# A change to a kernel

A Trainium2 kernel in raw Bass. Each change is traced through the code before it is run; then its result is given, and at the end why.

## The inputs

From the reference program:

~~~python
D_MODEL = 1024
BATCH = 1
SEQ = 512
DEPTH = 2
N_MIXERS = 2
RMS_EPS = 1e-6
ROPE_THETA = 10000.0
NEG_INF = -1e30
N_NSA_LAYERS = (DEPTH + 1) // 2
N_MLA_LAYERS = DEPTH // 2
NSA_HEADS = 16
NSA_HEAD_DIM = D_MODEL // NSA_HEADS
NSA_KV_GROUPS = 4
NSA_HEADS_PER_GROUP = NSA_HEADS // NSA_KV_GROUPS
CMP_LEN = 32
CMP_STRIDE = 16
CMP_CHUNKS = CMP_LEN // CMP_STRIDE
CMP_HIDDEN = 128
SEL_LEN = 64
SEL_RATIO = SEL_LEN // CMP_STRIDE
SEL_TOPK = 16
SEL_FORCE = 1e4
WINDOW = 512
NSA_Q_BLOCK = 64
NSA_Q_DIM = NSA_HEADS * NSA_HEAD_DIM
NSA_KV_DIM = NSA_KV_GROUPS * NSA_HEAD_DIM
NSA_IN_DIM = NSA_Q_DIM + 6 * NSA_KV_DIM + 3 * NSA_HEADS
MLA_HEADS = 8
MLA_NOPE_DIM = 128
MLA_ROPE_DIM = 64
MLA_V_DIM = 128
MLA_Q_LORA = 256
MLA_KV_LORA = 256
MLA_IN_DIM = MLA_Q_LORA + MLA_KV_LORA + MLA_ROPE_DIM
ATTN_Q_BLOCK = 128
MOE_GROUPS = 8
MOE_EXPERTS_PER_GROUP = 8
MOE_EXPERTS = MOE_GROUPS * MOE_EXPERTS_PER_GROUP
MOE_TOP_K = 2
MOE_FF = 256
MOE_BLOCK = 128
~~~

The reference program's inputs, by name, type and shape:

~~~text
x: float32 [1, 512, 1024]
norm_mix: float32 [2, 1024]
norm_ffn: float32 [2, 1024]
nsa_w_in: float32 [1, 1024, 2608]
nsa_cmp_pos: float32 [1, 2, 32, 64]
nsa_cmp_w1: float32 [1, 2, 2048, 128]
nsa_cmp_w2: float32 [1, 2, 128, 64]
nsa_q_norm: float32 [1, 64]
nsa_k_norm: float32 [1, 3, 64]
nsa_w_out: float32 [1, 1024, 1024]
mla_w_in: float32 [1, 1024, 576]
mla_q_lat_norm: float32 [1, 256]
mla_kv_lat_norm: float32 [1, 256]
mla_w_uq: float32 [1, 256, 1536]
mla_w_ukv: float32 [1, 256, 2048]
mla_q_nope_norm: float32 [1, 128]
mla_q_rope_norm: float32 [1, 64]
mla_k_nope_norm: float32 [1, 128]
mla_k_rope_norm: float32 [1, 64]
mla_w_out: float32 [1, 1024, 1024]
moe_w_group: float32 [2, 1024, 8]
moe_b_group: float32 [2, 8]
moe_w_expert: float32 [2, 1024, 64]
moe_b_expert: float32 [2, 64]
moe_w_gate: float32 [2, 64, 1024, 256]
moe_w_up: float32 [2, 64, 1024, 256]
moe_w_down: float32 [2, 64, 256, 1024]
~~~

## The kernel

This version passes the check below. Parts that the changes do not touch are left out, as marked.

~~~python
from contextlib import ExitStack
import numpy as np
import concourse.bass as bass
from concourse import mybir
F32 = mybir.dt.float32
I32 = mybir.dt.int32
BF16 = mybir.dt.bfloat16
U32 = mybir.dt.uint32
ALU = mybir.AluOpType
ACT = mybir.ActivationFunctionType
AX = mybir.AxisListType.X
P = 128
D = 1024
S = 512
TILES = S // P
KD = D // P
# ... lines 17 to 21 left out
EXPERTS = GROUPS * PER_GROUP
ROUTER = GROUPS + EXPERTS
TOPK = 2
FF = 256
ROWS = S * TOPK
CHUNKS = ROWS // P
BLOCK = 64
SLOTS = 4
# ... lines 30 to 33 left out
DH = 64
# ... lines 35 to 37 left out
CMP_SLOTS = 32
# ... lines 39 to 48 left out
NOPE = 128
ROPE = 64
QK = NOPE + ROPE
VDIM = 128
LORA = 256
# ... lines 54 to 58 left out
MLA_SCALE = QK ** -0.5
class Chain:
    def __init__(self, engine, semaphore):
        self.engine, self.semaphore, self.count, self.turn = engine, semaphore, 0, None
# ... lines 63 to 70 left out
        self.turn, self.each, self.before = turn, each, self.count
    def leave(self, turns):
        assert self.count - self.before == self.each, (self.count - self.before, self.each)
        self.turn = None
        self.count = self.before + turns * self.each
    def mark(self, instruction):
        self.count = self.count + 1
        instruction.then_inc(self.semaphore, 1)
    def join(self):
        self.engine.wait_ge(self.semaphore, self.value())
def build(nc, a, out, stages):
    with ExitStack() as ctx:
        def sb(name, shape, dt=F32):
            return ctx.enter_context(nc.sbuf_tensor("sb_" + name, shape, dt))
        def sem(name):
            return ctx.enter_context(nc.semaphore(name))
        ps = ctx.enter_context(nc.psum_tensor("ps", [P, 8, 512], F32))
# ... lines 88 to 93 left out
        ident = sb("ident", [P, P])
        minus_half = sb("minus_half", [P, 1])
        ring = sb("ring", [P, SLOTS, 3, KD * FF])
        xsT = sb("xsT", [P, KD, ROWS + BLOCK])
# ... lines 98 to 101 left out
        y_sb = sb("y_sb", [P, 2, 512])
# ... lines 103 to 126 left out
        pos = sb("pos", [P, TOPK, TILES])
        pos_u = sb("pos_u", [P, TOPK * TILES], U32)
        wt = sb("wt", [P, TOPK, TILES])
        count = sb("count", [P, 6, EXPERTS])
# ... lines 131 to 140 left out
        def xs_in(c):
            rows = hT[:, :, :].rearrange("p k n -> p (k n)") if c < CHUNKS // 2 else h[:, :, :].rearrange("p t n -> p (t n)")
            return rows[:, c % (CHUNKS // 2) * D:(c % (CHUNKS // 2) + 1) * D]
# ... lines 144 to 146 left out
        sorted_space = xsT[:, :, :].rearrange("p k n -> p (k n)")
        low_hot = sorted_space[:, 0:8 * P].rearrange("p (c n) -> p c n", c=TOPK * TILES)
        high_hot = sorted_space[:, 8 * P:8 * P + 64].rearrange("p (c n) -> p c n", c=TOPK * TILES)
        pos_low = sb("pos_low", [P, TOPK * TILES], U32)
        pos_high = sb("pos_high", [P, TOPK * TILES], U32)
        col_no = sb("col_no", [P, P])
# ... lines 153 to 160 stand in the diff
        scratch = xsT[:, :, :].rearrange("p k n -> p (k n)")
        h_space = h[:, :, :].rearrange("p t n -> p (t n)")
        hT_space = hT[:, :, :].rearrange("p k n -> p (k n)")
        tri = sb("tri", [P, P])
        turn = sb("turn", [P, 2, TILES, ROPE])
        def cut(space, at, *shape):
            size = int(np.prod(shape))
            v = space[:, at:at + size]
            if len(shape) == 2:
                v = v.rearrange("p (a b) -> p a b", a=shape[0])
            if len(shape) == 3:
                v = v.rearrange("p (a b c) -> p a b c", a=shape[0], b=shape[1])
            return v, at + size
        mla_gain = sb("mla_gain", [P, 2 * LORA + 2 * QK])
        mean_sq = sb("mean_sq", [P, 3, TILES])
        w_uq, at = cut(work, 0, 2, HEADS * QK)
        w_ukv, at = cut(work, at, 2, HEADS * KV_HEAD)
        m_probs, end = cut(work, 0, 4, 2, S)
        m_probsT, end = cut(work, end, 2, 2, S)
        assert end <= at
        qnT, at = cut(work, at, HEADS, S)
        knT, at = cut(work, at, HEADS, S)
        qrT, at = cut(work, at, MLA_PAIRS, S)
        krT, at = cut(work, at, S)
        assert at <= (SLOTS - 1) * 3 * KD * FF
        v_mla, _ = cut(h_space, 0, TILES, D)
        mla_w_out, _ = cut(scratch, 0, KD, D)
        cT, at = cut(scratch, 0, 4, S)
        c_rows, at = cut(scratch, at, 2, MLA_IN)
        kr_one, at = cut(scratch, at, TILES, ROPE)
# ... lines 191 to 204 stand in the diff
        w_in, _ = cut(slot0, 0, KD, MLA_IN)
        half_space = block_flat
        w_kv, _ = cut(slot0, 0, KD, KV_GROUPS * 2 * DH)
        w_odd, at = cut(slot0, 0, KD, GROUP_IN)
        qn_T, at = cut(slot0, at, 2, 2, S)
        last_normed, at = cut(slot0, 0, NORMED)
        last_rotated, at = cut(slot0, at, 4, P)
        last_first, at = cut(slot0, at, NORMED)
        last_second, at = cut(slot0, at, NORMED)
        assert at <= KD * GROUP_IN
        w_even, at = cut(scratch, 0, KD, GROUP_IN)
        cmp_w1, at = cut(scratch, at, CMP_LEN, CMP_HIDDEN)
        nsa_w_out, _ = cut(scratch, 0, KD, D)
        cmp_mask, at = cut(scratch, at, 2, TILES, CMP_SLOTS)
        k_blocks, at = cut(scratch, at, KV_GROUPS, 2 * CMP_SLOTS)
        qk_T, at = cut(work, 0, KV_GROUPS, 4, S)
        v_all, at = cut(work, at, TILES, KV_GROUPS, 2 * DH)
        cmp_PT, at = cut(work, at, KV_GROUPS, S)
        n_probs, early = cut(work, at, 4, 2, S)
        n_probsT, late = cut(work, early, 2, 2, S)
        kc_T, at = cut(work, at, KV_GROUPS + 1, S)
        normed, at = cut(work, at, 2, NORMED)
        rotated, at = cut(work, at, 4, P)
        assert at <= early
        rope_first, at = cut(work, early, NORMED)
        rope_second, at = cut(work, at, NORMED)
        nsa_gain, at = cut(work, at, SHARE + 3, DH)
        cmp_w2, at = cut(work, at, 2, DH)
        w_gates, at = cut(work, at, KD, GATES)
        assert at <= late
        cos_t, at = cut(h_space, 0, TILES, SHARE + 2, DH)
        sin_t, at = cut(h_space, at, TILES, SHARE + 2, DH)
        row_sq, at = cut(h_space, at, NORMED)
        gates, at = cut(h_space, at, TILES, GATES)
        cmp_probs, at = cut(half_space, 0, TILES * SHARE, CMP_SLOTS)
        gates_T, _ = cut(half_space, 0, S)
        cmp_p4 = cmp_probs.rearrange("p (t r) n -> p t r n", t=TILES)
        hidden, at = cut(half_space, at, 2, KV_GROUPS * CMP_SLOTS)
        k_cmp, at = cut(half_space, at, 2, DH)
        v_blocks, at = cut(y_flat, 0, KV_GROUPS, 2, P)
# ... lines 245 to 288 left out
        n_scaled = sem("n_scaled")
        n_turned = sem("n_turned")
# ... lines 291 to 296 stand in the diff
        mla_up_loaded = sem("mla_up_loaded")
        out_loaded = sem("out_loaded")
# ... lines 299 to 317 left out
        x_ready = sem("x_ready")
# ... lines 319 to 336 left out
        pos_ready = sem("pos_ready")
# ... lines 338 to 343 left out
        weights_loaded = [sem(f"weights_loaded{i}") for i in range(SLOTS)]
        block_ready = sem("block_ready")
        up_done = sem("up_done")
        silu_done = sem("silu_done")
# ... lines 348 to 350 left out
        down_done = sem("down_done")
        y_ready = sem("y_ready")
        y_written = [sem(f"y_written{u}") for u in range(2)]
        y_seen = sem("y_seen")
        extra_sent = sem("extra_sent")
        extra_made = sem("extra_made")
        ex = [{n: sem(f"extra{l}_{n}") for n in
               ("loaded", "block", "up", "silu", "hid", "turned", "hidT", "down", "y", "written")}
# ... lines 359 to 361 left out
        OUT_PARTS = 2 * TILES
        UP_BANKS = (0, 3)
# ... lines 364 to 372 stand in the diff
            return 4 + 2 * (s % 2)
        def unit_bank(u):
# ... lines 375 to 392 left out
        def _(sp):
            for t in range(TILES):
                sp.dma_start(x[:, t, :], a["x"][t * P:(t + 1) * P, :]).then_inc(x_loaded[t], 16)
            def moe_loads(l):
                done = l * EXPERTS
                for u in range(SLOTS):
                    if l > 0 and u == 0:
                        sp.wait_ge(down_done, done)
# ... lines 401 to 409 left out
                with sp.Fori(1, EXPERTS // SLOTS) as i:
                    for u in range(SLOTS):
                        sp.wait_ge(down_done, (i - 1) * SLOTS + (done + u + 1))
                        expert_weights(sp, l, i * SLOTS + u, u).then_inc(weights_loaded[u], 16)
# ... lines 414 to 420 stand in the diff
                        sp.wait_ge(ex[l]["down"], q + 1)
                        expert_weights(sp, l, e, 0).then_inc(ex[l]["loaded"], 16)
                    sp.wait_ge(ex[l]["down"], n + 1)
                    sp.sem_inc(y_seen, 1)
            mixers = [0]
            def mla_loads():
                sp.wait_ge(down_done, EXPERTS - 3)
                sp.dma_start(w_in, a["mla_w_in"].rearrange("(p k) n -> p k n", k=KD)).then_inc(mla_in_loaded, 16)
                sp.wait_ge(down_done, EXPERTS - 2)
                sp.dma_start(w_uq, a["mla_w_uq"].rearrange("(c p) n -> p c n", p=P)).then_inc(mla_up_loaded, 16)
                sp.wait_ge(down_done, EXPERTS - 1)
# ... lines 432 to 435 left out
            def nsa_loads():
# ... lines 437 to 444 left out
                sp.dma_start(w_odd, a["nsa_w_group"][1]).then_inc(odd_loaded, 16)
                sp.wait_ge(unit_done, TILES)
                sp.dma_start(w_even, a["nsa_w_group"][2]).then_inc(even_loaded, 16)
                sp.wait_ge(unit_done, 2 * TILES)
                sp.dma_start(w_odd, a["nsa_w_group"][3]).then_inc(odd_loaded, 16)
                sp.wait_ge(unit_done, 3 * TILES)
                sp.wait_ge(cmp_products, 1)
                mixers[0] += 1
                sp.dma_start(nsa_w_out, a["nsa_w_out"]).then_inc(out_loaded, 16)
            for ph in range(PHASES):
# ... lines 455 to 462 left out
            sp.wait_ge(x_ready, TILES * (len(stages)))
# ... lines 464 to 467 left out
        def _(pool):
# ... lines 469 to 480 left out
            step(pool.affine_select(out=ident[:, :], in_=ones[:, :], compare_op=ALU.is_equal, fill=0.0,
                                    base=0, pattern=[[-1, P]], channel_multiplier=1))
            step(pool.affine_select(out=below[:, :], in_=ones[:, :], compare_op=ALU.is_gt, fill=0.0,
                                    base=0, pattern=[[1, P]], channel_multiplier=-1))
# ... lines 485 to 504 left out
            pool.affine_select(out=tri[:, :], in_=tri[:, :], compare_op=ALU.is_ge, fill=NEG,
                               base=0, pattern=[[-1, P]], channel_multiplier=1).then_inc(consts_ready, 1)
# ... lines 507 to 510 left out
            def unit_scales(u):
                pool.wait_ge(u_summed, u + 1)
                step(pool.tensor_scalar(unit_ms[:, u % 2, :], unit_ms[:, u % 2, :], EPS, None, ALU.add))
                pool.tensor_tensor(unit_ms[:, u % 2, :], unit_ms[:, u % 2, :],
                                   minus_half[:, 0:1].to_broadcast([P, SHARE + 2]), ALU.pow).then_inc(u_scales, 1)
            def nsa_scales():
                for u in range(UNITS):
                    unit_scales(u)
                    if u == 0:
                        pool.dma_start(mla_gain[:, :], a["mla_gain"].partition_broadcast(P)).then_inc(small_loaded, 16)
                        pool.dma_start(mla_cols[:, :], a["mla_cols"]).then_inc(small_loaded, 16)
# ... lines 522 to 534 left out
            def moe_moves(l):
                pool.wait_ge(token_ready, l + 1)
                pool.wait_ge(rows_sent, 16 * TILES * (l + 1))
                for c in range(CHUNKS):
                    pool.indirect_dma_start(
                        out=xs_in(c), out_offset=None, in_=h_dram,
                        in_offset=bass.IndirectOffsetOnAxis(ap=token_of[:, c:c + 1], axis=0)).then_inc(rows_landed[c], 16)
                pool.wait_ge(tables_ready, l + 1)
                for j in range(2):
# ... lines 544 to 552 stand in the diff
                            out_offset=bass.IndirectOffsetOnAxis(ap=row_now[:, u:u + 1], axis=0),
# ... lines 554 to 568 stand in the diff
                    pool.wait_ge(ssq_ready, (n - 1) * TILES + t + 1)
                    step(pool.tensor_scalar(rstd[:, t:t + 1], ssq[:, t:t + 1], EPS, None, ALU.add))
                    pool.tensor_tensor(rstd[:, t:t + 1], rstd[:, t:t + 1], minus_half[:, 0:1], ALU.pow).then_inc(rstd_ready, 1)
# ... lines 572 to 584 left out
        def _(act):
            norms = [0]
            turns = [0]
# ... lines 588 to 591 left out
            def norm_squares(layer=None):
                n, m = norms[0], turns[0]
                norms[0] += 1
                def square(t):
                    if n == 0:
                        act.wait_ge(x_loaded[t], 16)
                    else:
                        act.wait_ge(x_ready, TILES * n - TILES + t + 1)
# ... lines 600 to 616 left out
            def moe_act(l):
# ... lines 618 to 622 left out
                base = l * EXPERTS
                def gate(done, u):
                    act.wait_ge(up_done, done + 1)
                    nc.scalar.activation(silu[:, :], ps[:, UP_BANKS[u], 0:P], ACT.Silu).then_inc(silu_done, 1)
                def turn_hidden(done):
                    act.wait_ge(hid_turned, done + 1)
                    nc.scalar.copy(hidT[:, :], ps[:, 1, 0:P]).then_inc(hidT_ready, 1)
# ... lines 630 to 637 left out
                turn_hidden(base)
                chunk_half(3)
                chunk_half(4)
                gate(base + 1, 1)
                chunk_half(5)
# ... lines 643 to 649 stand in the diff
                        turn_hidden(done)
                n = act.value_load(extra_n[0:1, l:l + 1], min_val=0, max_val=MAX_EXTRA)
# ... lines 652 to 658 stand in the diff
                        act.wait_ge(s["up"], q + 1)
                        nc.scalar.activation(silu[:, :], ps[:, 0, 0:P], ACT.Silu).then_inc(s["silu"], 1)
                        act.wait_ge(s["turned"], q + 1)
                        nc.scalar.copy(hidT[:, :], ps[:, 1, 0:P]).then_inc(s["hidT"], 1)
                        act.wait_ge(s["y"], q + 1)
                        for j in range(2):
                            act.dma_start(ys_dram[bass.ds(row, BLOCK), j * 512:(j + 1) * 512],
# ... lines 666 to 671 stand in the diff
                    act.wait_ge(c_done, t + 1)
                    if t >= 2:
                        act.wait_ge(c_turned, t - 1)
                    for j, (lo, hi) in enumerate(((0, LORA), (LORA, 2 * LORA), (2 * LORA, MLA_IN))):
                        bank = ps[:, 4 + 2 * (t % 2), lo:hi] if j < 2 else ps[:, 5 + 2 * (t % 2), 0:ROPE]
                        last = nc.scalar.activation(c_rows[:, t % 2, lo:hi], bank, ACT.Square, scale=(hi - lo) ** -0.5,
                                                    accum_out=mean_sq[:, j, t:t + 1])
                    last.then_inc(c_squares, 1)
                    if t >= 1:
                        act.wait_ge(c_turned, t)
                        nc.scalar.copy(cT[:, :, (t - 1) * P:t * P], ps[:, (t - 1) % 2, :].rearrange("p (c n) -> p c n", c=4)).then_inc(cT_ready, 1)
                def unit_rows(u):
# ... lines 684 to 693 left out
                    nc.scalar.activation(m_squares[:, 4 * NOPE:].rearrange("p (r d) -> p r d", r=2), q[:, :, NOPE:QK], ACT.Square,
                                         scale=ROPE ** -0.5).then_inc(u_squared, 1)
                    nc.scalar.copy(v_mla[:, t, 2 * pair * VDIM:(2 * pair + 2) * VDIM].rearrange("p (r d) -> p r d", r=2),
                                   kv[:, :, NOPE:KV_HEAD]).then_inc(v_taken, 1)
                def unit_columns(u):
# ... lines 699 to 701 left out
                    if u == 0:
                        act.wait_ge(mla_col_ready, 1)
# ... lines 704 to 706 left out
                    nc.scalar.copy(qrT[:, pair, cols], ps[:, 1, 0:P]).then_inc(qk_taken, 1)
# ... lines 708 to 710 left out
                nc.scalar.copy(cT[:, :, (t - 1) * P:t * P], ps[:, (t - 1) % 2, :].rearrange("p (c n) -> p c n", c=4)).then_inc(cT_ready, 1)
                for u in range(1, MLA_UNITS):
                    unit_rows(u)
                    if u == 3:
                        act.wait_ge(kr_turned, 1)
                        nc.scalar.copy(krT, ps[:, 1, :]).then_inc(krT_ready, 1)
# ... lines 717 to 729 left out
                for s in range(MLA_STEPS):
# ... lines 731 to 734 left out
                    nc.scalar.copy(m_probsT[:, s % 2, :, 0:n], ps[:, 2:4, 0:n]).then_inc(nT_ready, 1)
                    if s + 2 < MLA_STEPS:
                        exps(s + 2)
            def nsa_act():
                act.dma_start(gain[:, :], a["norm_mix"][0:1, :].partition_broadcast(P)).then_inc(first_gain, 16)
                norm_squares()
                for g in range(KV_GROUPS):
                    act.wait_ge(kv_done, g + 1)
                    nc.scalar.copy(kc_T[:, g, :], ps[:, 5 + g % 3, :]).then_inc(kv_taken, 1)
                act.wait_ge(gates_done, 1)
                nc.scalar.activation(gates_T[0:GATES, :], ps[0:GATES, 3, :], ACT.Exp, scale=-1.0).then_inc(gates_exp, 1)
                def unit_rows(u):
# ... lines 747 to 751 left out
                    nc.scalar.copy(v_all[:, t, g, :], ps[:, unit_bank(u), NORMED:GROUP_IN]).then_inc(v_taken, 1)
# ... lines 753 to 776 left out
                def spread_values():
                    act.wait_ge(cmp_products, 2)
                    for r in range(SHARE):
                        rows = slice(r * CMP_SLOTS, (r + 1) * CMP_SLOTS)
# ... lines 781 to 839 left out
        def _(pe):
# ... lines 841 to 854 left out
            def turn_tile(rows, n, t, after):
                pe.wait_ge(h_ready, n * TILES + t + 1)
                for half in range(2):
                    if t >= 2:
                        pe.wait_ge(hT_dve if half else hT_act, n * TILES + t - 1)
# ... lines 860 to 884 left out
            def turn_sums(l, n, t):
                pe.wait_ge(x_ready, TILES * 2 * l + t + 1)
                for half in range(2):
                    if t >= 2:
                        pe.wait_ge(hT_dve if half else hT_act, n * TILES + t - 1)
# ... lines 890 to 914 left out
            def moe_pe(l):
                pe.wait_ge(hots_ready, l + 1)
                for c in range(TOPK * TILES):
                    last = nc.tensor.matmul(ps[:, 0, 0:CHUNKS], low_hot[:, c, :], high_hot[:, c, :],
                                            start=(c == 0), stop=(c == TOPK * TILES - 1))
                last.then_inc(inverted, 1)
# ... lines 921 to 927 stand in the diff
                    pe.wait_ge(hid_done, n + (base + 1))
                    nc.tensor.transpose(ps[:, 1, 0:P], hid[:, :], ident[:, :]).then_inc(hid_turned, 1)
                def finish(n, u):
                    pe.wait_ge(hidT_ready, n + (base + 1))
                    expert_down(ring[:, u]).then_inc(down_done, 1)
                def down(n, u, turn):
                    turn_hidden(n)
                    finish(n, u)
# ... lines 936 to 953 left out
                up(1, 1, 0)
                turn_chunk(5)
                turn_chunk(6)
                turn_hidden(1)
# ... lines 958 to 971 stand in the diff
                pe.wait_ge(tables_ready, l + 1)
                n = pe.value_load(extra_n[0:1, l:l + 1], min_val=0, max_val=MAX_EXTRA)
                with pe.If(n > 0):
                    with pe.Fori(0, n) as q:
                        pe.wait_ge(s["block"], q + 1)
                        pe.wait_ge(s["loaded"], q * 16 + 16)
                        expert(ring[:, 0], x_block[:, 0], UP_BANKS[0]).then_inc(s["up"], 1)
# ... lines 979 to 986 stand in the diff
                mixers[0] += 1
                pe.wait_ge(out_loaded, 16 * (n + 1))
                turn = norms[0]
                norms[0] += 1
                def product(t, half, ks):
# ... lines 992 to 1013 left out
            def mla_pe():
# ... lines 1015 to 1058 left out
                def unit_columns(u):
# ... lines 1060 to 1069 left out
                    nc.tensor.transpose(ps[:, 1, 0:P], m_rotated[:, u % 2, :], ident[:, :]).then_inc(u_turned, 1)
# ... lines 1071 to 1088 left out
                def scores(s):
# ... lines 1090 to 1102 left out
                    for r in range(2):
                        rows = slice(r * ROPE, (r + 1) * ROPE)
# ... lines 1105 to 1144 left out
            def nsa_pe():
# ... lines 1146 to 1203 left out
                def pack():
# ... lines 1205 to 1207 left out
                    for m in range(CMP_LEN):
                        where = slice(m, m + CMP_STRIDE * (N_CMP - 1) + 1, CMP_STRIDE)
                        for a2 in range(2):
                            rows = slice(a2 * DH, (a2 + 1) * DH)
# ... lines 1212 to 1264 left out
                def scores(s):
# ... lines 1266 to 1275 left out
                    for r in range(2):
                        rows = slice(r * DH, (r + 1) * DH)
# ... lines 1278 to 1339 left out
        def _(dve):
            step = Chain(dve, dve_step)
            norms = [0]
            turns = [0]
# ... lines 1344 to 1368 left out
            def scale_router(l):
                dve.wait_ge(router_loaded, 48 * (l + 1))
                nc.vector.tensor_tensor(w_router[:, :, :], w_router[:, :, :],
                                        router_gain[:, :].unsqueeze(2).to_broadcast([P, KD, ROUTER]), ALU.mult
                                        ).then_inc(router_scaled, 1)
            def pick_tile(l, t):
# ... lines 1375 to 1383 left out
                first, second = e_best[:, t, 0:1], e_best[:, t, 1:2]
# ... lines 1385 to 1403 left out
                v.tensor_tensor(pick[:, 2, t, :], pick[:, 0, t, :], pick[:, 1, t, :], ALU.add).then_inc(picks_ready, 1)
            def route(l):
                v = nc.vector
                dve.wait_ge(counted, (l + 1) * TILES)
                total, upto, start, blocks, b_upto, b_from = (count[:, i] for i in range(6))
# ... lines 1409 to 1416 left out
                v.tensor_copy(pos_u[:, :], pos[:, :, :].rearrange("p k t -> p (k t)")).then_inc(pos_ready, 1)
                dve.wait_ge(pos_ready, l + 1)
# ... lines 1419 to 1431 left out
                v.engine_nop().then_inc(group_shift, 1)
# ... lines 1433 to 1459 left out
                step(v.tensor_reduce(extra_f[:, 0:1], row, AX, ALU.add))
                v.tensor_copy(extra_i[:, :], extra_f[:, 0:2]).then_inc(tables_ready, 1)
                dve.wait_ge(group_exp, 2 * (l + 1))
                step(v.tensor_reduce(w_work[:, 2], shares, AX, ALU.add))
# ... lines 1464 to 1469 stand in the diff
                def join_hidden(u):
                    nc.vector.tensor_tensor(hid[:, :], silu[:, :], ps[:, UP_BANKS[u], P:2 * P], ALU.mult).then_inc(hid_done, 1)
# ... lines 1472 to 1478 stand in the diff
                def chunk_half(c):
                    dve.wait_ge(chunk_turned, l * CHUNKS + c + 1)
                    nc.vector.tensor_copy(xsT[:, 4:8, c * P:(c + 1) * P],
                                          ps[:, CHUNK_BANK + 2 * (c % 2) + 1, :].rearrange("p (k n) -> p k n", k=4)).then_inc(xsT_dve, 1)
                def first_block(n, chunks):
# ... lines 1484 to 1486 left out
                    nc.vector.tensor_copy(x_block[:, n % 2], xsT[:, :, bass.ds(r, BLOCK)]).then_inc(block_ready, 1)
                chunk_half(0)
                first_block(0, 1)
                dve.wait_ge(silu_done, base + 1)
# ... lines 1491 to 1495 left out
                dve.wait_ge(silu_done, base + 2)
                join_hidden(1)
                for c in range(5, CHUNKS):
                    chunk_half(c)
                first_block(2, CHUNKS)
                first_block(3, CHUNKS)
# ... lines 1502 to 1521 stand in the diff
                        dve.wait_ge(s["silu"], q + 1)
# ... lines 1523 to 1537 stand in the diff
                norm_no, turn_no = norms[0], turns[0]
                norms[0] += 1
                turns[0] += 1
                for t in range(TILES):
# ... lines 1542 to 1544 left out
                    for half in range(2):
                        part = 2 * t + half
                        dve.wait_ge(out_done, n * OUT_PARTS + part + 1)
                        nc.vector.tensor_tensor(x[:, t, half * 512:(half + 1) * 512], x[:, t, half * 512:(half + 1) * 512],
                                                ps[:, 4 + part % OUT_BANKS, :], ALU.add).then_inc(out_added, 1)
# ... lines 1550 to 1552 left out
                    nc.vector.engine_nop().then_inc(x_ready, 1)
                turned_half(turn_no, TILES - 1)
                scale(norm_no, TILES - 1)
                pick_tile(layer, TILES - 1)
# ... lines 1557 to 1578 stand in the diff
                    for j, (lo, hi) in enumerate(((0, LORA), (LORA, 2 * LORA))):
                        step.mark(v.scalar_tensor_tensor(out=c_rows[:, t % 2, lo:hi], in0=ps[:, 4 + 2 * (t % 2), lo:hi],
                                                         scalar=mean_sq[:, j, t:t + 1], in1=g_lat[:, lo:hi],
                                                         op0=ALU.mult, op1=ALU.mult))
                    step(v.scalar_tensor_tensor(out=kr_one[:, t, :], in0=ps[:, 5 + 2 * (t % 2), 0:ROPE],
                                                scalar=mean_sq[:, 2, t:t + 1], in1=g_kr, op0=ALU.mult, op1=ALU.mult))
                    v.engine_nop().then_inc(c_ready, 1)
                def rotate_key():
# ... lines 1587 to 1589 left out
                    v.tensor_tensor(kr_rows, rope_a.unsqueeze(2).to_broadcast([P, TILES, 2, ROPE]),
                                    rope_b.unsqueeze(2).to_broadcast([P, TILES, 2, ROPE]), ALU.add).then_inc(kr_staged, 1)
                def unit_sums(u):
# ... lines 1593 to 1596 left out
                    v.tensor_reduce(unit_ms[:, u % 2, 4:6], m_squares[:, 4 * NOPE:].rearrange("p (r d) -> p r d", r=2), AX,
                                    ALU.add).then_inc(u_summed, 1)
                def unit_norm(u):
# ... lines 1600 to 1602 left out
                    rows = m_normed[:, u % 2, :].rearrange("p (r d) -> p r d", r=4)
# ... lines 1604 to 1612 left out
                def unit_rotate(u):
# ... lines 1614 to 1618 left out
                    v.tensor_tensor(m_rotated[:, u % 2, :].rearrange("p (r d) -> p r d", r=2), m_first, m_second,
                                    ALU.add).then_inc(u_rotated, 1)
# ... lines 1621 to 1654 left out
            def nsa_dve():
# ... lines 1656 to 1659 left out
                v.engine_nop().then_inc(nsa_consts, 1)
# ... lines 1661 to 1667 left out
                half = DH // 2
                heads = SHARE + 2
                def spread(tables, lo, hi):
                    return tables[:, :, lo:hi].unsqueeze(2).to_broadcast([P, TILES, heads, hi - lo])
                def gains_of(lo, hi):
                    return nsa_gain[:, 0:heads, lo:hi].unsqueeze(1).to_broadcast([P, TILES, heads, hi - lo])
# ... lines 1674 to 1691 left out
                def unit_rotate(u):
# ... lines 1693 to 1695 left out
                    rows = unit_normed(u).rearrange("p (r d) -> p r d", d=DH)
                    first = raw_first.rearrange("p (r d) -> p r d", d=DH)
# ... lines 1698 to 1720 left out
                def place_keys():
                    dve.wait_ge(cmp_products, 3)
                    for r in range(2):
                        rows = slice(r * DH, (r + 1) * DH)
# ... lines 1725 to 1808 left out
def layout(inputs):
    arrays = {}
    for name, value in inputs.items():
# ... lines 1812 to 1819 left out
        elif name == "moe_w_gate":
            down = np.asarray(inputs["moe_w_down"])
# ... lines 1822 to 1881 left out
~~~

## The check

Each version is built for the chip and then run in the instruction-level simulator with its race detector on. The run must end, and the outputs must be finite and agree with the reference within bounds. A version can fail by a data race, a semaphore race, a deadlock, NaN or inf, wrong values, a read of memory that it has not written, or a refusal by the build. The simulator fills memory that was never written with NaN and refuses most reads of bytes that still belong to an earlier tile. The race detector takes semaphore waits and drains, with what follows from them, as order. Queue order serves between TensorE's matmuls and transposes, except in the row-tile case below; on another engine it does not order a compute instruction's write after an earlier compute instruction's read, whatever the distance. It also counts as data races, when nothing orders them, two engines on one PSUM bank and 32-partition quadrant, reads included; two matmuls from different row tiles of one tiling mode into one bank and quadrant; and two Pool instructions in which different Q7 cores both read or both write the same 16 partitions, the cores being counted from each operand's start partition. A wait on an engine's compute instruction covers its earlier compute instructions. Most reads of SBUF or PSUM bytes last written under another tensor's name are refused, padding included.

## Change 1, to the kernel above

~~~diff
--- before.py
+++ after.py
@@ -153,8 +153,10 @@
         chunk_no = sb("chunk_no", [P, CHUNKS])
         token_no = sb("token_no", [P, TOPK, TILES])
         token_of = sb("token_of", [P, CHUNKS], U32)
-        y_in = xsT[:, :, :].rearrange("p k n -> p (k n)")[:, 0:TOPK * TILES * D].rearrange(
-            "p (b n) -> p b n", b=TOPK * TILES)
+        kept_end = sb("kept_end", [P, 2])
+        kept_in = sb("kept_in", [P, 3, TOPK * TILES])
+        kept_slot = sb("kept_slot", [P, 2, TOPK * TILES])
+        sent_wt = sb("sent_wt", [P, TOPK * TILES])
         h_dram = nc.dram_tensor("token_rows", (S, D), F32, kind="Internal").ap()
         ys_dram = nc.dram_tensor("expert_rows", (ROWS, D), F32, kind="Internal").ap()
         work = ring[:, 1:SLOTS].rearrange("p s i n -> p (s i n)")
@@ -191,14 +193,17 @@
         kr_rows, at = cut(scratch, at, TILES, 2, ROPE)
         rope_a, at = cut(scratch, at, TILES, ROPE)
         rope_b, at = cut(scratch, at, TILES, ROPE)
+        m_cos, at = cut(scratch, at, TILES, 2, ROPE)
+        m_sin, at = cut(scratch, at, TILES, 2, ROPE)
+        hits, end = cut(scratch, at, TOPK * TILES, BLOCK)
+        shares_of, end = cut(scratch, end, 2, TILES, 2 * BLOCK)
+        shares_T, end = cut(scratch, end, 2, S)
         m_squares, at = cut(scratch, at, 4 * NOPE + 2 * ROPE)
         m_normed, at = cut(scratch, at, 2, 4 * NOPE)
         m_rope, at = cut(scratch, at, 2, ROPE)
         m_first, at = cut(scratch, at, 2, ROPE)
         m_second, at = cut(scratch, at, 2, ROPE)
         m_rotated, at = cut(scratch, at, 2, 2 * ROPE)
-        m_cos, at = cut(scratch, at, TILES, 2, ROPE)
-        m_sin, at = cut(scratch, at, TILES, 2, ROPE)
         mla_cols = sb("mla_cols", [P, 2])
         mla_col = sb("mla_col", [P, 1])
         slot0 = ring[:, 0].rearrange("p i n -> p (i n)")
@@ -291,6 +296,12 @@
         nT_ready = sem("nT_ready")
         n_weighed = sem("n_weighed")
         o_out = sem("o_out")
+        sent_ready = sem("sent_ready")
+        shares_made = sem("shares_made")
+        shares_turned = sem("shares_turned")
+        shares_ready = sem("shares_ready")
+        y_kept = sem("y_kept")
+        kept_done = sem("kept_done")
         mla_col_ready = sem("mla_col_ready")
         small_loaded = sem("small_loaded")
         mla_in_loaded = sem("mla_in_loaded")
@@ -364,9 +375,13 @@
         OUT_BANKS = 2
         CHUNK_BANK = 4
         FIRST = 2
+        SENT = EXPERTS - 2
+        SENT_PAIRS = SENT // 2
         FFN_ROWS = (1, 3)
         SMALL = 16 * 2
         NSA_SMALL = 16 * 6
+        def kept_bank(t):
+            return (4, 6, 0, 2)[t]
         def mla_bank(u):
             return 2 + 2 * (u % 3)
         def mla_score_bank(s):
@@ -414,7 +429,7 @@
                 sp.wait_ge(extra_made, 16 * 2 * (l + 1))
                 n = sp.value_load(extra_n[0:1, l:l + 1], min_val=0, max_val=MAX_EXTRA)
                 with sp.If(n > 0):
-                    sp.wait_ge(down_done, done + EXPERTS)
+                    sp.wait_ge(down_done, done + SENT)
                     sp.sem_inc(ex[l]["down"], 1)
                     with sp.Fori(0, n) as q:
                         e = sp.value_load(extra_t[0:1, l, 0, bass.ds(q, 1)], min_val=0, max_val=EXPERTS - 1)
@@ -544,9 +559,9 @@
                     pool.dma_start(extra_t[0:1, l, j, :], extra_i[0:MAX_EXTRA, j:j + 1]).then_inc(extra_made, 16)
                 if l + 1 < LAYERS and 3 in stages:
                     load_router(l + 1)
-                with pool.Fori(0, EXPERTS // 2) as i:
+                with pool.Fori(0, SENT_PAIRS) as i:
                     for u in range(2):
-                        pool.wait_ge(y_ready, i * 2 + (l * EXPERTS + u + 1))
+                        pool.wait_ge(y_ready, i * 2 + (l * SENT + u + 1))
                         pool.sem_inc(y_seen, 1)
                         pool.indirect_dma_start(
                             out=ys_dram.rearrange("r (j n) -> (r j) n", j=2),
@@ -554,15 +569,16 @@
                             in_=y_sb[:, u, :], in_offset=None, bounds_check=2 * ROWS - 1, oob_is_err=False
                         ).then_inc(y_written[u], 16)
                 for u in range(2):
-                    pool.wait_ge(y_written[u], 8 * EXPERTS * (l + 1))
+                    pool.wait_ge(y_written[u], 16 * SENT_PAIRS * (l + 1))
                 pool.wait_ge(extra_sent, l + 1)
-                pool.wait_ge(pos_ready, l + 1)
+                pool.wait_ge(sent_ready, l + 1)
                 for t in range(TILES):
                     for k in range(TOPK):
                         c = k * TILES + t
                         pool.indirect_dma_start(
-                            out=y_in[:, c, :], out_offset=None, in_=ys_dram,
-                            in_offset=bass.IndirectOffsetOnAxis(ap=pos_u[:, c:c + 1], axis=0)
+                            out=xs_in(c), out_offset=None, in_=ys_dram,
+                            in_offset=bass.IndirectOffsetOnAxis(ap=pos_u[:, c:c + 1], axis=0),
+                            bounds_check=ROWS - 1, oob_is_err=False
                         ).then_inc(rows_landed[c], 16)
             def norm_scales(n):
                 for t in range(TILES):
@@ -643,7 +659,7 @@
                 chunk_half(6)
                 turn_hidden(base + 1)
                 chunk_half(7)
-                with act.Fori(1, EXPERTS // 2) as i:
+                with act.Fori(1, SENT_PAIRS) as i:
                     for u in range(2):
                         done = i * 2 + (base + u)
                         gate(done, u)
@@ -652,7 +668,7 @@
                 s = ex[l]
                 with act.If(n > 0):
                     for u in range(2):
-                        act.wait_ge(y_written[u], 8 * (base + EXPERTS))
+                        act.wait_ge(y_written[u], 16 * SENT_PAIRS * (l + 1))
                     act.wait_ge(extra_made, 16 * 2 * (l + 1))
                     with act.Fori(0, n) as q:
                         row = act.value_load(extra_t[0:1, l, 1, bass.ds(q, 1)], min_val=0, max_val=ROWS - BLOCK)
@@ -666,6 +682,12 @@
                                           y_sb[j * BLOCK:(j + 1) * BLOCK, 0, :]).then_inc(s["written"], 16)
                         act.wait_ge(s["written"], q * 32 + 32)
                 nc.scalar.nop().then_inc(extra_sent, 1)
+                gate(base + SENT, 0)
+                turn_hidden(base + SENT)
+                act.wait_ge(shares_turned, l + 1)
+                nc.scalar.copy(shares_T, ps[:, 4:6, :]).then_inc(shares_ready, 1)
+                gate(base + SENT + 1, 1)
+                turn_hidden(base + SENT + 1)
             def mla_act():
                 norm_squares()
                 for t in range(TILES):
@@ -921,7 +943,7 @@
                 base = l * EXPERTS
                 loads = l * (EXPERTS // SLOTS)
                 def up(n, u, turn):
-                    pe.wait_ge(block_ready, n + (l * (EXPERTS + 2) + 1))
+                    pe.wait_ge(block_ready, n + (base + 1))
                     pe.wait_ge(weights_loaded[u], (turn + (loads + 1)) * 16)
                     expert(ring[:, u], x_block[:, u % 2], UP_BANKS[u % 2]).then_inc(up_done, 1)
                 def turn_hidden(n):
@@ -958,14 +980,14 @@
                 turn_chunk(7)
                 finish(1, 1)
                 up(FIRST, FIRST, 0)
-                turns = (EXPERTS - FIRST - 2) // SLOTS
+                turns = (SENT - FIRST) // SLOTS - 1
                 with pe.Fori(0, turns) as i:
                     for u in range(SLOTS):
                         n = u + FIRST
                         up(i * SLOTS + (n + 1), (n + 1) % SLOTS, i + (n + 1) // SLOTS)
                         down(i * SLOTS + n, n % SLOTS, i + n // SLOTS)
-                for n in range(EXPERTS - 2, EXPERTS):
-                    if n + 1 < EXPERTS:
+                for n in range(SENT - SLOTS, SENT):
+                    if n + 1 < SENT:
                         up(n + 1, (n + 1) % SLOTS, (n + 1) // SLOTS)
                     down(n, n % SLOTS, n // SLOTS)
                 s = ex[l]
@@ -979,8 +1001,36 @@
                         pe.wait_ge(s["hid"], q + 1)
                         nc.tensor.transpose(ps[:, 1, 0:P], hid[:, :], ident[:, :]).then_inc(s["turned"], 1)
                         pe.wait_ge(s["hidT"], q + 1)
-                        pe.wait_ge(y_ready, base + EXPERTS)
+                        pe.wait_ge(y_ready, (l + 1) * SENT)
                         expert_down(ring[:, 0]).then_inc(s["down"], 1)
+                def kept_sums(t, u):
+                    if u == 0 and t == 0:
+                        pe.wait_ge(shares_ready, l + 1)
+                    if t == 0 or (u == 1 and t == 2):
+                        pe.wait_ge(y_kept, 2 * l + u + 1)
+                    for j in range(2):
+                        rows = slice(j * BLOCK, (j + 1) * BLOCK)
+                        last = nc.tensor.matmul(ps[:, kept_bank(t) + j, :], shares_T[rows, u, t * P:(t + 1) * P], y_sb[rows, u, :],
+                                                start=(u == 0), stop=(u == 1))
+                    if u == 1:
+                        last.then_inc(kept_done, 1)
+                n = SENT
+                up(n, n % SLOTS, n // SLOTS)
+                pe.wait_ge(shares_made, l + 1)
+                for u in range(2):
+                    for t in range(TILES):
+                        last = nc.tensor.transpose(ps[:, 4 + u, t * P:(t + 1) * P], shares_of[:, u, t, :], ident[:, :])
+                last.then_inc(shares_turned, 1)
+                up(n + 1, (n + 1) % SLOTS, (n + 1) // SLOTS)
+                down(n, n % SLOTS, n // SLOTS)
+                kept_sums(0, 0)
+                kept_sums(1, 0)
+                down(n + 1, (n + 1) % SLOTS, (n + 1) // SLOTS)
+                kept_sums(0, 1)
+                kept_sums(1, 1)
+                for t in range(2, TILES):
+                    for u in range(2):
+                        kept_sums(t, u)
             def project_out(w, layer):
                 pe.wait_ge(o_out, PAIRS + layer * MLA_PAIRS)
                 n = mixers[0]
@@ -1464,6 +1514,56 @@
                 step(v.scalar_tensor_tensor(out=w_work[:, 2], in0=w_work[:, 1], scalar=1.0, in1=w_work[:, 2], op0=ALU.add, op1=ALU.mult))
                 step(v.reciprocal(wt[:, 0], w_work[:, 2]))
                 step(v.tensor_tensor(wt[:, 1], wt[:, 0], w_work[:, 1], ALU.mult))
+            def split_rows(l):
+                v = nc.vector
+                upto, start = count[:, 1], count[:, 2]
+                pos8 = pos[:, :, :].rearrange("p k t -> p (k t)")
+                wt8 = wt[:, :, :].rearrange("p k t -> p (k t)")
+                step(v.scalar_tensor_tensor(out=kept_end[:, :], in0=start[:, SENT:EXPERTS], scalar=float(BLOCK),
+                                            in1=upto[:, SENT:EXPERTS], op0=ALU.add, op1=ALU.min))
+                for u in range(2):
+                    first = start[:, SENT + u:SENT + u + 1]
+                    step.mark(v.tensor_scalar(kept_in[:, u], pos8, kept_end[:, u:u + 1], None, ALU.is_lt))
+                    step(v.tensor_scalar(kept_slot[:, u], pos8, first, None, ALU.subtract))
+                    step(v.scalar_tensor_tensor(out=kept_in[:, u], in0=kept_slot[:, u], scalar=0.0, in1=kept_in[:, u],
+                                                op0=ALU.is_ge, op1=ALU.mult))
+                    step(v.scalar_tensor_tensor(out=kept_slot[:, u], in0=kept_slot[:, u], scalar=float(ROWS), in1=kept_in[:, u],
+                                                op0=ALU.subtract, op1=ALU.mult))
+                    step(v.tensor_scalar(kept_slot[:, u], kept_slot[:, u], float(ROWS), None, ALU.add))
+                step(v.tensor_tensor(kept_in[:, 2], kept_in[:, 0], kept_in[:, 1], ALU.add))
+                step(v.tensor_tensor(kept_in[:, 0], kept_in[:, 2], wt8, ALU.mult))
+                step.mark(v.tensor_tensor(sent_wt[:, :], wt8, kept_in[:, 0], ALU.subtract))
+                step(v.scalar_tensor_tensor(out=kept_in[:, 2], in0=kept_in[:, 2], scalar=float(4 * ROWS), in1=pos8,
+                                            op0=ALU.mult, op1=ALU.add))
+                v.tensor_copy(pos_u[:, :], kept_in[:, 2]).then_inc(sent_ready, 1)
+            def spread_shares(l):
+                v = nc.vector
+                wt8 = wt[:, :, :].rearrange("p k t -> p (k t)")
+                for u in range(2):
+                    step(v.tensor_tensor(hits, col_no[:, 0:BLOCK].unsqueeze(1).to_broadcast([P, TOPK * TILES, BLOCK]),
+                                         kept_slot[:, u].unsqueeze(2).to_broadcast([P, TOPK * TILES, BLOCK]), ALU.is_equal))
+                    step(v.tensor_tensor(hits, hits, wt8.unsqueeze(2).to_broadcast([P, TOPK * TILES, BLOCK]), ALU.mult))
+                    step.mark(v.tensor_tensor(shares_of[:, u].rearrange("p t (j n) -> p t j n", j=2),
+                                              hits[:, 0:TILES].unsqueeze(2).to_broadcast([P, TILES, 2, BLOCK]),
+                                              hits[:, TILES:2 * TILES].unsqueeze(2).to_broadcast([P, TILES, 2, BLOCK]), ALU.add))
+                step.join()
+                v.engine_nop().then_inc(shares_made, 1)
+            def mla_tables():
+                v = nc.vector
+                scale_router(1)
+                g_qr = mla_gain[:, 2 * LORA + NOPE:2 * LORA + QK]
+                half = ROPE // 2
+                dve.wait_ge(small_loaded, SMALL)
+                step.mark(v.tensor_tensor(mla_col[:, :], mla_cols[:, 0:1], mla_cols[:, 1:2], ALU.mult))
+                step(v.tensor_scalar(g_qr, g_qr, MLA_SCALE, None, ALU.mult))
+                v.tensor_scalar(mla_col[:, :], mla_col[:, :], MLA_SCALE, None, ALU.mult).then_inc(mla_col_ready, 1)
+                def spread(table, lo, hi):
+                    return table[:, :, lo:hi].unsqueeze(2).to_broadcast([P, TILES, 2, hi - lo])
+                def gains_of(lo, hi):
+                    return g_qr[:, lo:hi].unsqueeze(1).unsqueeze(1).to_broadcast([P, TILES, 2, hi - lo])
+                step.mark(v.tensor_tensor(m_cos, spread(turn[:, 0], 0, ROPE), gains_of(0, ROPE), ALU.mult))
+                step.mark(v.tensor_tensor(m_sin[:, :, :, 0:half], spread(turn[:, 1], 0, half), gains_of(half, ROPE), ALU.mult))
+                step(v.tensor_tensor(m_sin[:, :, :, half:ROPE], spread(turn[:, 1], half, ROPE), gains_of(0, half), ALU.mult))
             def moe_dve(l):
                 route(l)
                 base = l * EXPERTS
@@ -1472,7 +1572,7 @@
                 def keep_rows(i, u):
                     dve.wait_ge(down_done, i * 2 + (base + u + 1))
                     if l > 0 or not isinstance(i, int):
-                        dve.wait_ge(y_written[u], i * 16 + 16 * (EXPERTS // 2) * l)
+                        dve.wait_ge(y_written[u], i * 16 + 16 * SENT_PAIRS * l)
                     nc.vector.tensor_copy(row_now[:, u:u + 1], row_of[:, bass.ds(i * 2 + u, 1)])
                     nc.vector.tensor_copy(y_sb[:, u, :], ps[:, 2, :]).then_inc(y_ready, 1)
                 dve.wait_ge(tables_ready, l + 1)
@@ -1502,20 +1602,26 @@
                 keep_rows(0, 1)
                 def take_block(where, buffer):
                     return nc.vector.tensor_copy(x_block[:, buffer], xsT[:, :, bass.ds(where, BLOCK)])
-                with dve.Fori(1, EXPERTS // 2) as i:
+                with dve.Fori(1, SENT_PAIRS - 1) as i:
                     for u in range(2):
                         dve.wait_ge(silu_done, i * 2 + (base + u + 1))
                         join_hidden(u)
                         r = dve.value_load(start_i[0:1, l, bass.ds(i * 2 + (u + 2), 1)], min_val=0, max_val=ROWS)
                         take_block(r, u).then_inc(block_ready, 1)
                         keep_rows(i, u)
+                for u in range(2):
+                    dve.wait_ge(silu_done, base + SENT - 2 + u + 1)
+                    join_hidden(u)
+                    if u == 0:
+                        split_rows(l)
+                    keep_rows(SENT_PAIRS - 1, u)
                 s = ex[l]
                 n = dve.value_load(extra_n[0:1, l:l + 1], min_val=0, max_val=MAX_EXTRA)
                 with dve.If(n > 0):
                     for u in range(2):
-                        dve.wait_ge(y_written[u], 8 * (base + EXPERTS))
+                        dve.wait_ge(y_written[u], 16 * SENT_PAIRS * (l + 1))
                     dve.wait_ge(extra_made, 16 * 2 * (l + 1))
-                    dve.wait_ge(block_ready, (EXPERTS + 2) * (l + 1))
+                    dve.wait_ge(block_ready, base + SENT)
                     with dve.Fori(0, n) as q:
                         r = dve.value_load(extra_t[0:1, l, 1, bass.ds(q, 1)], min_val=0, max_val=ROWS)
                         take_block(r, 0).then_inc(s["block"], 1)
@@ -1523,15 +1629,33 @@
                         nc.vector.tensor_tensor(hid[:, :], silu[:, :], ps[:, 0, P:2 * P], ALU.mult).then_inc(s["hid"], 1)
                         dve.wait_ge(s["down"], q + 2)
                         nc.vector.tensor_copy(y_sb[:, 0, :], ps[:, 2, :]).then_inc(s["y"], 1)
+                for u in range(2):
+                    r = dve.value_load(start_i[0:1, l, SENT + u:SENT + u + 1], min_val=0, max_val=ROWS)
+                    take_block(r, u).then_inc(block_ready, 1)
+                spread_shares(l)
+                def keep_here(u):
+                    dve.wait_ge(down_done, base + SENT + u + 1)
+                    if u == 0:
+                        dve.wait_ge(extra_sent, l + 1)
+                    dve.wait_ge(y_written[u], 16 * SENT_PAIRS * (l + 1))
+                    nc.vector.tensor_copy(y_sb[:, u, :], ps[:, 2, :]).then_inc(y_kept, 1)
+                dve.wait_ge(silu_done, base + SENT + 1)
+                join_hidden(0)
+                if l == 0:
+                    mla_tables()
+                keep_here(0)
+                dve.wait_ge(silu_done, base + SENT + 2)
+                join_hidden(1)
+                keep_here(1)
                 for t in range(TILES):
                     for k in range(TOPK):
                         c = k * TILES + t
                         dve.wait_ge(rows_landed[c], 32 * l + 32)
-                        add = nc.vector.scalar_tensor_tensor(out=x[:, t, :], in0=y_in[:, c, :], scalar=wt[:, k, t:t + 1],
-                                                             in1=x[:, t, :], op0=ALU.mult, op1=ALU.add)
-                        if k < TOPK - 1:
-                            step(add)
-                    add.then_inc(x_ready, 1)
+                        step(nc.vector.scalar_tensor_tensor(out=x[:, t, :], in0=xs_in(c), scalar=sent_wt[:, c:c + 1],
+                                                            in1=x[:, t, :], op0=ALU.mult, op1=ALU.add))
+                    dve.wait_ge(kept_done, l * TILES + t + 1)
+                    nc.vector.tensor_tensor(x[:, t, :], x[:, t, :], ps[:, kept_bank(t):kept_bank(t) + 2, :].rearrange("p b n -> p (b n)"),
+                                            ALU.add).then_inc(x_ready, 1)
             def add_output(layer):
                 n = mixers[0]
                 mixers[0] += 1
@@ -1557,22 +1681,9 @@
             mixers = [0]
             def mla_dve():
                 v = nc.vector
-                scale_router(1)
                 g_lat = mla_gain[:, 0:2 * LORA]
-                g_qr = mla_gain[:, 2 * LORA + NOPE:2 * LORA + QK]
                 g_kr = mla_gain[:, 2 * LORA + QK + NOPE:2 * LORA + 2 * QK]
                 half = ROPE // 2
-                dve.wait_ge(small_loaded, SMALL)
-                step.mark(v.tensor_tensor(mla_col[:, :], mla_cols[:, 0:1], mla_cols[:, 1:2], ALU.mult))
-                step(v.tensor_scalar(g_qr, g_qr, MLA_SCALE, None, ALU.mult))
-                v.tensor_scalar(mla_col[:, :], mla_col[:, :], MLA_SCALE, None, ALU.mult).then_inc(mla_col_ready, 1)
-                def spread(table, lo, hi):
-                    return table[:, :, lo:hi].unsqueeze(2).to_broadcast([P, TILES, 2, hi - lo])
-                def gains_of(lo, hi):
-                    return g_qr[:, lo:hi].unsqueeze(1).unsqueeze(1).to_broadcast([P, TILES, 2, hi - lo])
-                step.mark(v.tensor_tensor(m_cos, spread(turn[:, 0], 0, ROPE), gains_of(0, ROPE), ALU.mult))
-                step.mark(v.tensor_tensor(m_sin[:, :, :, 0:half], spread(turn[:, 1], 0, half), gains_of(half, ROPE), ALU.mult))
-                step(v.tensor_tensor(m_sin[:, :, :, half:ROPE], spread(turn[:, 1], half, ROPE), gains_of(0, half), ALU.mult))
                 norm()
                 for t in range(TILES):
                     dve.wait_ge(c_scales, t + 1)
~~~

### Trace

**Step 1. Inventory, in diff order.**
- New SBUF tensors `kept_end`, `kept_in`, `kept_slot`, `sent_wt` are added. `y_in` (a view of xsT) goes.
- In `scratch` (xsT), `m_cos` and `m_sin` move forward, and `hits`, `shares_of`, `shares_T` are overlaid after them.
- Six semaphores are added, plus SENT = 62, SENT_PAIRS = 31 and `kept_bank` = 4, 6, 0, 2.
- SP: the extra part waits for `down_done` at done + 62.
- Pool: 31 pairs are scattered. The gathers go to `xs_in(c)` (h and hT) with a bounds check, after `sent_ready`.
- ACT: loop to 31. Experts 62 and 63 come after the extras, with a copy of banks 4-5 to `shares_T`.
- PE: `block_ready` counts change, the tail covers 58..61, then the extras, share transposes, experts 62 and 63, and `kept_sums`.
- DVE: `split_rows`, `spread_shares` and `mla_tables` are added, the last sent pair is peeled out of the loop, `keep_here` is added, and the final sum changes.

**Step 2. Space in xsT.** xsT holds 8 * 1088 = 8704 floats per partition. cT ends at 2048, c_rows 3200, kr_one 3456, kr_rows 3968, rope_a 4224, rope_b 4480, m_cos 4992, m_sin 5504, hits 6016, shares_of 7040, shares_T 8064. It fits. The mla buffers that overlay hits and the shares are written only in the MLA phase, behind `kept_done` and `x_ready`.

**Step 3. PE loop counts.** turns = (62 - 2)//4 - 1 = 14. Trip 0 downs 2..5 and ups 3..6. Trip 13 downs 54..57 and ups up to 58. The tail downs 58..61 and ups 59..61. Then expert 62 uses slot 2 and expert 63 slot 3. `block_ready` per layer: four first blocks, 2 * 29 in the loop, then two more, which makes 64 and agrees with `n + (base + 1)`.

**Step 4. Could the new tail deadlock?** PE issues up(62) and then waits for `shares_made`. DVE gives that after its two `take_block`s and before it waits for `silu_done` 63. ACT runs gate(62), then turn_hidden(62) on `hid_turned`, then waits `shares_turned`, which PE has already issued ahead of down(62). `mla_tables` waits `router_loaded` 96, and Pool issues `load_router(1)` before its scatter loop. `keep_here(0)` waits `extra_sent`, which ACT increments before gate(62). No cycle appears.

**Step 5. PSUM banks.** Banks 4-5 are read by ACT's `shares_T` copy, and `kept_sums(0, 0)` waits `shares_ready`. Banks 0, 1, 3 were last read before `hid_done` and `hidT_ready` of expert 63. Bank 2 is last read by `keep_here(1)`, and `kept_sums(0, 1)` waits `y_kept` at 2l + 2 before t = 2 and 3 start. Each kept group spans one start and one stop in its own bank, so no group clears another's bits.

**Step 6. Scatter buffers, peeled pair.** `keep_rows(i, u)` writes `row_now[:, u]` and `y_sb[:, u, :]`, which Pool's scatter of the pair before reads. Its guard is

`if l > 0 or not isinstance(i, int): dve.wait_ge(y_written[u], i * 16 + ...)`

Trip by trip at l = 0:
- `keep_rows(0, u)`: i is the int 0. No wait is needed, because no scatter precedes it.
- Loop i = 1: i is a loop value, so the wait is `y_written[u]` >= 16, the scatter of pair 0.
- Loop i = 29, the last trip of `dve.Fori(1, SENT_PAIRS - 1)`: the wait is >= 464, scatters 0..28.
- New call `keep_rows(SENT_PAIRS - 1, u)`: i is the Python int 30 and l is 0. The condition is False, so the wait for 480 is not issued.

Does another wait cover the scatter of pair 29? Between the trip i = 29 and the peeled call, DVE waits only for `silu_done` 61 or 62 and `down_done` 61 or 62. Those come from ACT and PE. In the printed expert path neither ACT nor PE waits on `y_written` before `extra_sent`; PE's up, hidden turn and down wait on `block_ready`, `weights_loaded`, `hid_done` and `hidT_ready`. SP's weight loads wait on `down_done`. `split_rows` waits only on DVE's own chain. `y_ready` shows that DVE's copy is finished, not that Pool's DMA has read it. By the Trainium skill's DMA page, the ordering a kernel author has over a transfer is its completion semaphore, and here none is waited on.

So `tensor_copy(y_sb[:, u, :], ps[:, 2, :])` for experts 60 and 61 is unordered with the scatters of experts 58 and 59, which read the same bytes. The same holds for `row_now[:, u:u + 1]`. In layer 1 the `l > 0` arm issues the wait, so only layer 0 is exposed.

**Step 7. `spread_shares`.** An instruction given to `step(...)` is already issued when the call starts, so any wait comes after it. `mark` only increments. For u = 0 the last instruction, `step.mark(... shares_of[:, 0] ... hits ...)`, reads `hits`. The next DVE instruction, for u = 1, is `v.tensor_tensor(hits, ...)`, which writes the same 512 floats. `step.join()` stands only after the loop. The checker does not take DVE queue order as ordering a write after an earlier read. This is a second unordered pair, in both layers.

**Step 8. First `hits` write against `take_block`.** `take_block(r, 1)` reads xsT columns r..r+63, and no wait separates it from the write of `hits`. Floats 5504..6015 are k = 5, columns 64..575. Experts 62 and 63 start near rows 992 and 1008 under ordinary routing, so the bytes are disjoint. `shares_of` at 6016 does reach the block's columns, but two waited steps come before it. Closed for balanced routing.

**Step 9. Gathers into h and hT.** Skipped indices keep the token rows gathered earlier, which are finite, and `sent_wt` is 0 there. PE's reads of those rows precede the sent outputs that Pool awaits. DVE's reads are stepped before the next norm writes h. The destination of ACT's squares is left out.

**Step 10. MLA loads.** `w_in` goes to slot 0 at `down_done` 61, and SP reaches it only after its extra part. `w_uq` (3072 floats) stays in slot 1 at 62. The w_ukv region reaches slot 2, free at 63. Consistent.

**Step 11. Weighing.** Two unordered pairs stand. The peeled `keep_rows(30, u)` in layer 0 comes first in the program. The reuse of `hits` follows soon after. Neither depends on routing data. No hang, refusal or certain wrong value precedes them. The forecast is that the race detector reports `y_sb` or `row_now` against the scatter of pair 29, with `hits` as the next report.

Verdict before the run: it fails with a data race (chance of passing: 4 in 100).

### Result

The version failed with a data race.

~~~text
RaceCondition: Single-core race (core 0)
WRITE(sb_row_now) without proper synchronization with prior op READ(sb_row_now) that updates y_written0 to 480, but this WRITE only waited on y_written0 >= 464.
Prior Instruction I-500 :  PL DMACopy out=[dt.float32@expert_rows_set:[[512, 2048], [1, 512]]] in=[dt.float32@sb_y_sb_set:[[1024, 128], [1, 512]], dt.uint32@sb_row_now_set:[[2, 128], [1, 1]], R[Pool_val_2047_498]] queue=qPoolDynamic mode=Copy oob_is_err=False cce_op=AluOpType.bypass single_packet=False ant_dge_precooked=False  update:S[y_written0]+=16
Current Instruction I-7263 : DVE TensorCopy wait:S[down_done]>=61 out=[dt.uint32@sb_row_now_set:[[2, 128], [1, 1]]] in=[dt.uint32@sb_row_of_set+60:[[64, 128], [1, 1]]] 
~~~

## Trying a fix

Step 6 found this fault. The DVE write of `row_now` with source column 60 is the peeled `keep_rows(SENT_PAIRS - 1, 0)`; it holds only `y_written0` >= 464, while the scatter of pair 29 raises it to 480. Step 7's `hits` reuse and Step 8's unwaited `take_block` read are mended too.

~~~diff
--- before.py
+++ after.py
@@ -1544,5 +1544,5 @@
                                          kept_slot[:, u].unsqueeze(2).to_broadcast([P, TOPK * TILES, BLOCK]), ALU.is_equal))
                     step(v.tensor_tensor(hits, hits, wt8.unsqueeze(2).to_broadcast([P, TOPK * TILES, BLOCK]), ALU.mult))
-                    step.mark(v.tensor_tensor(shares_of[:, u].rearrange("p t (j n) -> p t j n", j=2),
+                    step(v.tensor_tensor(shares_of[:, u].rearrange("p t (j n) -> p t j n", j=2),
                                               hits[:, 0:TILES].unsqueeze(2).to_broadcast([P, TILES, 2, BLOCK]),
                                               hits[:, TILES:2 * TILES].unsqueeze(2).to_broadcast([P, TILES, 2, BLOCK]), ALU.add))
@@ -1572,5 +1572,5 @@
                 def keep_rows(i, u):
                     dve.wait_ge(down_done, i * 2 + (base + u + 1))
-                    if l > 0 or not isinstance(i, int):
+                    if l > 0 or not isinstance(i, int) or i > 0:
                         dve.wait_ge(y_written[u], i * 16 + 16 * SENT_PAIRS * l)
                     nc.vector.tensor_copy(row_now[:, u:u + 1], row_of[:, bass.ds(i * 2 + u, 1)])
@@ -1633,4 +1633,5 @@
                     r = dve.value_load(start_i[0:1, l, SENT + u:SENT + u + 1], min_val=0, max_val=ROWS)
                     take_block(r, u).then_inc(block_ready, 1)
+                dve.wait_ge(block_ready, (l + 1) * EXPERTS)
                 spread_shares(l)
                 def keep_here(u):
~~~

The peeled call now waits for 30 * 16 = 480 in layer 0, and `keep_rows(0, u)` still waits for nothing there. `step` puts the read of `hits` before its rewrite. The new wait asks for 64 block increments per layer, all issued by DVE beforehand, so it cannot deadlock. The remaining risk is a second fault behind the first, in the gathers into `h` and `hT` or in left-out lines; a pass is more likely than not. Chance of passing: 77 in 100.

The patched version passed the check.

The run confirms that the three edits together build and pass, though not on a chip; no edit was tested alone. The `y_written` wait cures the reported fault. The other two order the `hits` rewrite and, for skewed routing, the block reads. The forecast's "still waits for nothing there" is false: `keep_rows(0, u)` waits on `down_done`, and skips only the `y_written` wait.

## Why change 1 failed

The rule that decides the case is in the Trainium skill's DMA page: only the full completion increment shows that a transfer is over. Before the change, the only Python int given to `keep_rows` was 0, which has no earlier scatter in layer 0, and every later pair was a loop value.

A chip is exposed too. If the scatter is late, the scatter of expert 58 or 59 can take the indices or data of expert 60 or 61.

The trace in hindsight. The forecast was right, and step 6 decided it. One sentence of step 6 is false as written: with extras (`n > 0`) ACT does wait on `y_written` before it increments `extra_sent`. That wait comes after ACT's work for experts 60 and 61, so it does not order the peeled writes, and the conclusion stands.

Step 7's second fault was not reached by the first run. The patched version does not have it, since the `shares_of` instruction goes through `step(...)`. Whether the checker would have reported it was not run. That step and the edit to the `shares_of` instruction both rely on the body of `Chain`'s call, which is left out.

Step 8's closure holds only for the routing it assumes; the patched version waits for both block copies and does not need it for the writes of `hits`. Step 9 leaves ACT's squares open, and step 10 rests partly on left-out loads. The failing result settles only step 6; the pass adds no reason for the others.

To carry over. When a trip of a hardware loop is peeled into Python calls, evaluate each build-time guard such as `isinstance(i, int)` for the new constant, and check that each wait the trip needs on DMAs from earlier trips is still issued.
